# A change to a kernel

A Trainium2 kernel in raw Bass. Each change is traced through the code before it is run; then its result is given, and at the end why.

## The inputs

From the reference program:

~~~python
D_MODEL = 2048
BATCH = 1
SEQ = 512
DEPTH = 1
CHUNK = 64
D_RWKV = D_MODEL // 2
D_HGRN = D_MODEL - D_RWKV
RWKV_HEAD = 64
RWKV_HEADS = D_RWKV // RWKV_HEAD
DECAY_RANK = max(32, int(round(1.8 * D_RWKV ** 0.5 / 32)) * 32)
A_RANK = max(32, int(round(1.8 * D_RWKV ** 0.5 / 32)) * 32)
VRES_RANK = max(32, int(round(1.3 * D_RWKV ** 0.5 / 32)) * 32)
HGRN_EXPAND = 128
HGRN_HEADS = D_HGRN // HGRN_EXPAND
HGRN_HEAD_V = D_HGRN // HGRN_HEADS
RWKV_COLS = 4 * D_RWKV + DECAY_RANK + A_RANK
HGRN_COLS = 4 * D_HGRN
IN_COLS = RWKV_COLS + HGRN_COLS
ALPHA = (2 * DEPTH) ** 0.25
BETA = (8 * DEPTH) ** -0.25
LN_EPS = 1e-5
GN_EPS = 64e-5
RMS_EPS = 1e-5
LB_FLOOR = 1e-30
DEPTH_2 = 2
Q_BLOCK = 128
N_MIXERS = 2
EPS = 1e-6
A_HEADS = 16
A_NOPE = 128
A_ROPE = 64
A_QK = A_NOPE + A_ROPE
A_V = 128
A_Q_LORA = 512
A_KV_LORA = 512
A_WIDTH = A_HEADS * A_V
A_IN = A_Q_LORA + A_KV_LORA + A_ROPE + A_WIDTH
ROPE_THETA = 10000.0
B_HEADS = 8
B_HD = 128
B_V = 2 * B_HD
def setup_inputs(seed=0):
    out = dict(first_inputs(seed))
    for name, value in second_inputs(seed + 1).items():
        if name != "x":
            out[name + "_2"] = value
    return out
def setup_inputs(seed=0):
    import zlib
    import numpy as np
    out = dict(_drawn_inputs(seed))
    spreads = {}
    factors = {'w_decay_up': 8.0,
     'a0': 5.928,
     'k_k': 8.0,
     'k_a': 5.586,
     'ln_x_w': 5.898,
     'ln_x_b': 8.0,
     'g_norm_w': 4.612,
     'a_norm_2': 8.0,
     'a_q_norm_2': 8.0,
     'a_kv_norm_2': 8.0,
     'a_q_gain_2': 8.0,
     'a_k_gain_2': 8.0,
     'b_norm_2': 3.537,
     'b_q_gain_2': 6.818,
     'b_k_gain_2': 6.805,
     'b_lambda_q2_2': 11.087,
     'b_subln_2': 62.168,
     'b_lambda_k1_2': 4.473}
    for name, (base, spread) in spreads.items():
        noise = np.random.default_rng([zlib.crc32(name.encode()), seed]).standard_normal(out[name].shape)
        drawn = base * np.exp(spread * noise) if base else spread * noise
        out[name] = __import__('jax').numpy.asarray(drawn.astype(out[name].dtype))
    for name, factor in factors.items():
        out[name] = (out[name] * factor).astype(out[name].dtype)
    return out
~~~

## The kernel

This version passes the check below. Parts that the changes do not touch are left out, as marked.

~~~python
from contextlib import ExitStack
import numpy as np
import concourse.bass as bass
from concourse import mybir
ACT = mybir.ActivationFunctionType
ALU = mybir.AluOpType
AX = mybir.AxisListType
F32 = mybir.dt.float32
F32R = mybir.dt.float32r
I32 = mybir.dt.int32
P = 128
SEQ = 512
# ... lines 13 to 59 left out
for _name, _rows in (("ln_w", 16), ("ln_b", 16), ("a_norm", 16), ("b_norm", 16), ("q_norm", 4), ("kv_norm", 4),
                     ("q_nope", 1), ("q_rope", 1), ("k_nope", 1), ("k_rope", 1), ("b_q", 1), ("b_k", 1),
                     ("subln", 2), ("lq1", 1), ("lk1", 1), ("lq2", 1), ("lk2", 1)):
# ... lines 63 to 108 left out
        self.sem, self.order, self.at = sem, names.split(), 0
        self.n = len(self.order)
        assert len(set(self.order)) == self.n
    def done(self, name, turn=0):
        return turn * self.n + (self.order.index(name) + 2)
    def mark(self, name):
        assert self.order[self.at % self.n] == name, (self.order[self.at % self.n], name)
        self.at += 1
        return self.sem
    def so_far(self, turn=0):
        return turn * self.n + (self.at % self.n + 1)
    def after(self, turns=1):
# ... lines 121 to 135 left out
    def take(self, name, cols, dtype=F32):
        t = self.nc.alloc_sbuf_tensor_at(name, [P, cols], dtype, offset=self.at)
        self.at += -(-4 * cols // 32) * 32
        assert self.at <= self.end, (name, self.at - self.end)
        return t
# ... lines 141 to 151 left out
def build(nc, io):
    stack = ExitStack()
    with stack:
        sem = lambda name: stack.enter_context(nc.semaphore(name))
        steps_of = {"pe": [], "act": [], "dve": []}
        def steps(name, names):
            steps_of[name.split("_")[-1]].append(sem(name))
            return Steps(steps_of[name.split("_")[-1]][-1], names)
# ... lines 160 to 163 left out
        work = [stack.enter_context(nc.psum_tensor(f"work{b}", [P, 512], F32)) for b in range(4)]
# ... lines 165 to 245 left out
        def multiply(pe, out, w_h, w_l, a_h, a_l, start, stop):
            pe.matmul(out, w_h, a_h, start=start, stop=False)
            pe.matmul(out, w_h, a_l, start=False, stop=False)
            return pe.matmul(out, w_l, a_h, start=False, stop=stop)
        def project(pe, unit, tile, bank, parity=0):
            for h in range(2):
# ... lines 252 to 255 left out
                for k in range(UNIT_KB):
                    b = h * UNIT_KB + k
                    mm = multiply(pe, proj[bank][:, :], hi_v[:, s, k], lo_v[:, s, k], xh[:, b], xl[:, b],
# ... lines 259 to 264 left out
        def run(gen, parts=None):
            if parts is None:
                for _ in gen:
                    pass
            else:
                for _ in range(parts):
                    next(gen, None)
# ... lines 272 to 286 left out
        rows2_names = (("ln_w", "ln_w"), ("ln_b", "ln_b"), ("a_norm", "a_norm_2"), ("b_norm", "b_norm_2"),
                       ("q_norm", "a_q_norm_2"), ("kv_norm", "a_kv_norm_2"), ("b_q", "b_q_gain_2"),
                       ("b_k", "b_k_gain_2"), ("subln", "b_subln_2"), ("lq1", "b_lambda_q1_2"),
                       ("lk1", "b_lambda_k1_2"), ("lq2", "b_lambda_q2_2"), ("lk2", "b_lambda_k2_2"))
        const_dmas = [0]
        x_blocks = lambda v, n: v[:, 4 * (n % 4):4 * (n % 4) + 4, n // 4 * P:(n // 4 + 1) * P]
        def load_constants(sp):
# ... lines 294 to 296 left out
            for rows, table, names in ((rows1, R1, rows1_names), (rows2, R2, rows2_names)):
                for row, name in names:
                    r, n = table[row]
                    load(rows[r:r + n, :], io[name].rearrange("a (r c) -> (a r) c", c=P))
# ... lines 301 to 373 left out
        RSQRT = "half_bits guess rx rh rw rv ry sx sh out_"
        def rsqrt_steps(dve, steps, turn, scratch, y, w, out, tag=""):
# ... lines 376 to 411 left out
        def tagged(tag):
            return " ".join(tag + s for s in RSQRT.split())
# ... lines 414 to 417 left out
        PR_DVE = steps("prep_dve", "d_k s_k kx d_r s_r a lw kt km L rk Lx ss " + RSQRT + " rsx K kkn kka B ends A R")
        RW_PE = steps("rw_pe", "AB0 AB1 AK0 AK1 Vs Ks Bs T0 " + lv("Y{0} G{0} X{0}").replace(f" G{LEVELS[-1]}", "") + " " +
                      ch("AS{0} U{0} S{0} O{0}", NC_R - 1) + " AS7 U7 O7 back")
        RW_ACT = steps("rw_act", "tz Vs Ks Bs T0 " + " ".join(f"Sd{c}" for c in range(1, NC_R - 1)) + " gsq")
        RW_DVE = steps("rw_dve", "d_v s_v bv mB0 mB1 mK0 mK1 tt1 tt2 d_z s_z zz " + lv("Y{0} T{0} X{0}").replace(f" T{LEVELS[-1]}", "") + " " +
                       ch("AS{0} U{0} S{0}", NC_R - 1) + " AS7 U7 gmean gcen gvar gvar2 " + tagged("g_") +
# ... lines 424 to 452 left out
        HEADS = (slice(0, 64), slice(64, 128))
# ... lines 454 to 505 left out
        def rwkv_within_pe(pe, p):
# ... lines 507 to 509 left out
            for name, left, banks in (("AB", b_s, (3, 1)), ("AK", k_s, (0, 2))):
                for half in range(2):
# ... lines 512 to 516 left out
                    for c in range(4 * half, 4 * half + 4):
                        for hs in HEADS:
                            mm = pe.matmul(work[banks[half]][hs, (c % 4) * P:(c % 4 + 1) * P],
                                           left[hs, c * 64:(c + 1) * 64], ar[hs, c], start=True, stop=True)
# ... lines 521 to 523 left out
            for name, src, bank, free in (("Vs", sh[:, V_], 3, "mB0"), ("Ks", k_s, 1, "mB1"), ("Bs", b_s, 0, "mK0")):
                need(RW_DVE, free)
                hold()
                for c in range(NC_R):
                    for hs in HEADS:
                        mm = pe.matmul(work[bank][hs, c64(c)], src[hs, c64(c)], ident[hs, hs], start=True, stop=True)
# ... lines 530 to 533 left out
            for c in range(NC_R):
                for hs in HEADS:
                    mm = pe.matmul(work[2][hs, c64(c)], tri_t[hs, c64(c)], ident[hs, hs], start=True, stop=True)
# ... lines 537 to 539 left out
            for m in LEVELS:
# ... lines 541 to 543 left out
                for c in range(NC_R):
                    for hs in HEADS:
                        mm = pe.matmul(work[0][hs, c64(c)], nb[hs, c, 0], tri[hs, c64(c)], start=True, stop=True)
# ... lines 547 to 550 left out
                for c in range(NC_R if m < LEVELS[-1] else 0):
                    for hs in HEADS:
                        even, _ = halves(y_m[hs, c64(c)], m)
                        mm = pe.matmul(work[1][hs, c32(c)], tri_t[hs, c64(c)], even, start=True, stop=True)
                if m < LEVELS[-1]:
                    mm.then_inc(RW_PE.mark(f"G{m}"), 1)
                for c in range(NC_R):
                    for hs in HEADS:
                        _, odd = halves(tri_t[hs, c64(c)], m)
                        mm = pe.matmul(work[2][hs, c32(c)], y_m[hs, c64(c)], odd, start=True, stop=True)
                mm.then_inc(RW_PE.mark(f"X{m}"), 1)
                yield 2
        def rwkv_chunks_pe(pe, p, prep):
# ... lines 564 to 566 left out
            for c in range(NC_R):
# ... lines 568 to 570 left out
                if c:
                    need(RW_DVE, f"S{c - 1}")
                hold()
                for hs in HEADS:
                    if c:
                        pe.matmul(work[0][hs, 0:64], ar[hs, c, 0], st[hs, old], start=True, stop=False)
                    mm = pe.matmul(work[0][hs, 0:64], nk[hs, c, 0], v_t[hs, c64(c)], start=(c == 0), stop=True)
# ... lines 578 to 581 left out
                for hs in HEADS:
                    mm = pe.matmul(work[0][hs, 64:128], tri_t[hs, c64(c)], as_s[hs, :], start=True, stop=True)
# ... lines 584 to 587 left out
                if c < NC_R - 1:
                    for hs in HEADS:
                        pe.matmul(work[0][hs, 128:192], b_t[hs, c64(c)], u_s[hs, :], start=True, stop=False)
                        mm = pe.matmul(work[0][hs, 128:192], k_t[hs, c64(c)], v_t[hs, c64(c)], start=False, stop=True)
                    mm.then_inc(RW_PE.mark(f"S{c}"), 1)
                for hs in HEADS:
                    if c:
                        pe.matmul(work[3][hs, c64(c)], ar[hs, c, 1], st[hs, old], start=True, stop=False)
                    pe.matmul(work[3][hs, c64(c)], nb[hs, c, 1], u_s[hs, :], start=(c == 0), stop=False)
                    mm = pe.matmul(work[3][hs, c64(c)], nk[hs, c, 1], v_t[hs, c64(c)], start=False, stop=True)
# ... lines 598 to 602 left out
            for c in range(NC_R):
                for hs in HEADS:
                    mm = pe.matmul(work[0][hs, c64(c)], g_cen[hs, c64(c)], ident[hs, hs], start=True, stop=True)
# ... lines 606 to 652 left out
        def rwkv_chunks_act(act, p, prep):
            need = lambda steps, name: act.wait_ge(steps.sem, steps.done(name, p))
            need(RW_DVE, f"X{LEVELS[-1]}")
            for c in range(1, NC_R - 1):
                if c in PREP_ACT_BEFORE:
                    next(prep, None)
                need(RW_DVE, f"S{c - 1}")
# ... lines 660 to 753 left out
            done(dve.tensor_tensor(ar[:, :, 1, :], tokens(sh[:, R_], 64), tokens(e_inc, 64), ALU.mult), "R")
# ... lines 755 to 796 left out
        def rwkv_chunks_dve(dve, p, prep):
# ... lines 798 to 801 left out
            for c in range(NC_R):
# ... lines 803 to 813 left out
                need(RW_PE, f"S{c}")
                new = slice(((c + 1) % 2) * 64, ((c + 1) % 2) * 64 + 64)
                if c == 0:
                    done(dve.tensor_scalar(st[:, new], work[0][:, 128:192], ends[:, 0:1], None, ALU.mult), f"S{c}")
                else:
                    need(RW_ACT, f"Sd{c}")
                    need(RW_PE, f"O{c - 1}")
                    done(dve.scalar_tensor_tensor(st[:, new], work[0][:, 128:192], ends[:, c:c + 1], st_d[:, :],
                                                  ALU.mult, ALU.add), f"S{c}")
# ... lines 823 to 853 left out
        def out_half(pe, st_, i, j, h):
# ... lines 855 to 859 left out
            for k in range(UNIT_KB):
                b = h * UNIT_KB + k
                pe.wait_ge(st_.lo.sem, st_.lo.done(f"lo{b}"))
                mm = multiply(pe, proj[(st_.tile + j + 3) % 4][:, :], hi_v[:, s, k], lo_v[:, s, k],
# ... lines 864 to 905 left out
        hg_steps.append("m1 a1 S1 S2 S3 ms " + RSQRT + " o1 out")
# ... lines 907 to 940 left out
        def hgrn_mix_pe(pe, h):
# ... lines 942 to 971 left out
            for c in range(TB):
                cs = slice(c * P, (c + 1) * P)
                if c:
                    need(HG_DVE, f"S{c}")
# ... lines 976 to 1054 left out
        def hgrn_mix_dve(dve, h):
# ... lines 1056 to 1120 left out
            for c in range(1, TB):
# ... lines 1122 to 1125 left out
                else:
# ... lines 1127 to 1129 left out
                    done(dve.scalar_tensor_tensor(new, hst[:, ((c - 1) % 2) * P:((c - 1) % 2) * P + P],
                                                  t[6][:, c * P - 1:c * P], kv, ALU.mult, ALU.add), f"S{c}")
            need(HG_PE, "ss")
            done(dve.tensor_scalar(work[2][:, 16:20], work[2][:, 0:4], 1.0 / P, RMS_EPS, ALU.mult, ALU.add), "ms")
# ... lines 1134 to 1150 left out
        def rows_by_token(pe, bank, rows):
            pe.sem_inc(pe_waited, 1)
            for b in range(TB):
                mm = pe.transpose(bank[:, b * P:(b + 1) * P], rows[:, b * P:(b + 1) * P], ident)
# ... lines 1155 to 1246 left out
        k_rope = a6.take("k_rope", SEQ)
# ... lines 1248 to 1266 left out
        LN_DVE = steps("ln_dve", "e mm var pos mean zero " + RSQRT + " " +
                       " ".join(f"c{k} n{k}" + (f" lo{k - 1}" if k else "") for k in range(KB)) +
                       f" lo{KB - 1} " + kl("a{0}") + " ms " + tagged("r_"))
        POS = steps("pos_dve", "pos chunk chunk2 ccol ccol2 mk0 mk1 mk2 mk3 ang t n r1 r2 r3 r4 clip "
                    "t2 n2 q1 q2 q3 q4 shift clip2 gains kg k1 k2 k3")
# ... lines 1272 to 1327 left out
        def lat_act(act):
# ... lines 1329 to 1356 left out
            act.activation(g_tanh[0][:, :], k_rope[:, :], ACT.Square).then_inc(POS_ACT.mark("sqp"), 1)
# ... lines 1358 to 1370 left out
        def lat_dve(dve):
# ... lines 1372 to 1386 left out
            def low(k):
                dve.wait_ge(LN_ACT.sem, LN_ACT.done(f"hi{k}"))
                done(dve.scalar_tensor_tensor(xl[:, k], mix_v[:, k], p2("a_norm", k), xh[:, k].bitcast(F32),
                                              ALU.mult, ALU.subtract), f"lo{k}")
            for k in range(KB):
# ... lines 1392 to 1395 left out
                if k:
                    low(k - 1)
            low(KB - 1)
# ... lines 1399 to 1453 left out
            scaled(k_rope[:, :], U_KPE + 1, proj[BANK(T_KPE, 0)])
            dve.wait_ge(tile_free, T_KPE + 1)
            dve.wait_ge(gate_used, A_HEADS)
            ts("kg", n, k_rope[:, :], p2("k_rope"), float(A_QK ** 0.5), ALU.mult, ALU.mult)
            dve.wait_ge(POS_ACT.sem, POS_ACT.done("sqp"))
            chain()
            done(dve.tensor_tensor(k_rope[:, :], n, cos[:, :], ALU.mult), "k1")
            dve.wait_ge(POS_PE.sem, POS_PE.done("rot"))
            done(dve.tensor_tensor(posf, work[1][:, :], sin[:, :], ALU.mult), "k2")
            chain()
            done(dve.tensor_tensor(k_rope[:, :], k_rope[:, :], posf, ALU.add), "k3")
            def add_squares(k):
                dve.wait_ge(LN2_ACT.sem, LN2_ACT.done(f"sq{k}"))
                dve.wait_ge(LN2_DVE.sem, LN2_DVE.so_far())
                dve.tensor_tensor(lsq[0][:, :], lsq[0][:, :], lsq[1][:, :], ALU.add).then_inc(LN2_DVE.mark(f"a{k}"), 1)
            for k in range(LB):
                scaled(lat[:, k], U_LAT + 2 * k + 1, proj[BANK(T_LAT, k)])
                if k:
                    add_squares(k)
            latent_norm(dve, 0, "q")
            for k in range(LB, 2 * LB):
                scaled(lat[:, k], U_LAT + 2 * k + 1, proj[BANK(T_LAT, k)])
                if k > LB:
                    add_squares(k)
            stage_end(dve, 5, [(tile_free, T_LAT + 2 * LB), (POS.sem, POS.after())])
            for k in range(LB):
                latent_low(dve, k)
            latent_norm(dve, 1, "kv")
            for k in range(LB, 2 * LB):
                latent_low(dve, k)
        def token_rinv(dve, steps, sums):
            dve.wait_ge(steps.sem, steps.so_far())
            dve.tensor_scalar(work[0][:, 16:20], sums, 1.0 / D_MODEL, EPS, ALU.mult, ALU.add)\
               .then_inc(steps.mark("ms"), 1)
            rsqrt(dve, steps, 0, work[0][:, 16:24], n_small[:, 64:68], n_small[:, 32:36], n_small[:, 56:60], "r_")
        a7 = Arena(nc, x_start, o_start)
        lat_hi = tokens(a7.take("lat_hi", 2 * LB * SEQ, F32R)[:, :], SEQ)
        lat_lo = tokens(a7.take("lat_lo", 2 * LB * SEQ, F32R)[:, :], SEQ)
        mla_start = a7.at
        LN2_PE = steps("latn_pe", "s0 q_rstd s1 kv_rstd")
        LN2_ACT = steps("latn_act", " ".join(f"sq{k}" for k in range(2 * LB)) + " " +
                        " ".join(f"hi{k}" for k in range(2 * LB)))
        of_q = lambda text: " ".join(text.format(k) for k in range(LB))
        of_kv = lambda text: " ".join(text.format(k) for k in range(LB, 2 * LB))
        added = lambda x: " ".join(f"a{LB * x + k}" for k in range(1, LB)) + " "
        LN2_DVE = steps("latn_dve", added(0) + "q_ms " + tagged("q_") + " " + of_q("n{0}") + " " + added(1) +
                        of_q("lo{0}") + " kv_ms " + tagged("kv_") + " " + of_kv("n{0} ") + of_kv("lo{0}"))
        def latent_norm(dve, x, name):
            chain = lambda: dve.wait_ge(LN2_DVE.sem, LN2_DVE.so_far())
            done = lambda ins, step: ins.then_inc(LN2_DVE.mark(step), 1)
            dve.wait_ge(LN2_PE.sem, LN2_PE.done(f"s{x}"))
            dve.wait_ge(tile_free, T_LAT + LB * x + LB)
            chain()
            done(dve.tensor_scalar(work[2][:, 16:20], work[2][:, 0:4], 1.0 / A_LORA, EPS, ALU.mult, ALU.add), name + "_ms")
            rsqrt(dve, LN2_DVE, 0, work[2][:, 16:24], l_small[:, 0:4], l_small[:, 8:12], l_small[:, 4:8], name + "_")
            dve.wait_ge(LN2_PE.sem, LN2_PE.done(name + "_rstd"))
            for k in range(LB):
                done(dve.scalar_tensor_tensor(lat[:, LB * x + k], lat[:, LB * x + k], p2(name + "_norm", k), work[3][:, :],
                                              ALU.mult, ALU.mult), f"n{LB * x + k}")
        def latent_low(dve, k):
            dve.wait_ge(LN2_ACT.sem, LN2_ACT.done(f"hi{k}"))
            dve.tensor_tensor(lat_lo[:, k], lat[:, k], lat_hi[:, k].bitcast(F32), ALU.subtract)\
               .then_inc(LN2_DVE.mark(f"lo{k}"), 1)
        def lat_weights(sp):
            gates_at = 2 * A_LORA + A_ROPE
            out_weights(sp, GATES, a_w_in[:, gates_at:gates_at + D_MODEL])
            for h in range(2):
                slot = (U_KPE + h) % RAW_SLOTS
                src = a_w_in[h * 1024:(h + 1) * 1024, 2 * A_LORA:2 * A_LORA + A_ROPE]\
                    .rearrange("(k p) c -> p k c", p=P)
                load_unit(sp, U_KPE + h, slot, [(raw_v[:, slot, :, x * 64:x * 64 + 64], src) for x in range(2)])
            with sp.Fori(0, 2) as i:
                for j in range(LB):
                    column_units(sp, a_w_in, U_LAT + 8 * i, j, (LB * i + j) * P, U_LAT % RAW_SLOTS)
        HB = 2 * TB
        pipe = range(HB + 2)
        def piped(first, second, third, order=(0, 1, 2), n=HB):
            text = []
            for k in range(n + 2):
                for x in order:
                    if 0 <= k - x < n:
# ... lines 1535 to 1544 stand in the diff
            at = a8.at
            plain = a8.take(f"mla_{name}", SEQ)
            return plain, a8.over(f"mla_{name}_part", at, SEQ, F32R)[:, :]
# ... lines 1548 to 1558 stand in the diff
        m_small = a8.take("mla_small", 16 * 3)
        a8b = Arena(nc, lat_start, lat_start + 4 * 2 * LB * SEQ)
        m_vt = [a8b.take(f"mla_v_tok{h}", SEQ) for h in range(2)]
        m_sc = [a8b.take(f"mla_scores{n}", SEQ) for n in range(2)]
        m_e = [a8b.take(f"mla_exp{n}", SEQ) for n in range(2)]
        m_p = [a8b.take(f"mla_probs{n}", SEQ) for n in range(2)]
        m_pt = g_tanh
        LAT_OF = (0, 0, 0, LB, LB, LB, LB)
        UNIT_OF = (0, 0, 1, 2, 3, 2, 3)
        BLOCKS_OF = (range(0, 4), range(4, 8), range(0, 4), range(0, 8, 2), range(0, 8, 2),
                     range(1, 8, 2), range(1, 8, 2))
        def mla_weights(sp):
            q_up = io["a_w_q_up_2"].rearrange("a k c -> (a k) c")
            kv_up = io["a_w_kv_up_2"].rearrange("a k c -> (a k) c")
            with sp.Fori(0, A_HEADS // 2) as i:
                slot = lambda j: (U_MLA + j) % RAW_SLOTS
                cols = lambda w, c, n: w[:, bass.ds(c, n)].rearrange("(k p) c -> p k c", p=P)
                load_unit(sp, U_MLA + 4 * i, slot(0),
                          [(raw_v[:, slot(0), 4 * h:4 * h + 4], cols(q_up, (2 * i + h) * A_QK, A_NOPE))
                           for h in range(2)])
                load_unit(sp, U_MLA + 4 * i + 1, slot(1),
                          [(raw_v[:, slot(1), 0:4, h * 64:h * 64 + 64], cols(q_up, (2 * i + h) * A_QK + A_NOPE, A_ROPE))
                           for h in range(2)])
                for h in range(2):
                    at = slot(2 + h) * 1024
                    load_unit(sp, U_MLA + 4 * i + 2 + h, slot(2 + h),
                              [(raw[:, at + 512 * q:at + 512 * (q + 1)].rearrange("p (k c) -> p k c", k=2),
                                cols(kv_up[256 * q:256 * (q + 1), :], (2 * i + h) * 256, 256)) for q in range(2)])
        def mla_project(pe, i):
            unit, tile = U_MLA + 4 * i, T_MLA + 7 * i
            for j in range(7):
                pe.wait_ge(w_split, PIECES * (RAW_SLOTS + unit + UNIT_OF[j] + 1))
                pe.wait_ge(tile_free, tile + (j - 2 if j < 3 else j - 3))
                s = (U_MLA + UNIT_OF[j]) % SPLIT_SLOTS
                for n, k in enumerate(BLOCKS_OF[j]):
                    b = LAT_OF[j] + n
                    mm = multiply(pe, proj[j % 4][:, :], hi_v[:, s, k], lo_v[:, s, k], lat_hi[:, b], lat_lo[:, b],
                                  n == 0, n == LB - 1)
# ... lines 1597 to 1602 stand in the diff
            run(part, 5)
# ... lines 1604 to 1625 stand in the diff
              .then_inc(MA_PE.mark("rot"), 1)
            run(part, 2)
            run(part, 1)
            need(MA_ACT, "sq4")
            for h in range(2):
                row_sums(pe, work[2], h, m_sq[h][:, :], last=False)
            for h in range(2):
                row_sums(pe, work[2], 2 + h, m_sq[3 + h][:, :])
            for h in range(2):
                mm = row_sums(pe, work[2], h, m_sq[2][:, :], head_ones[:, 64 * h:64 * h + STRIP], first=False)
            mm.then_inc(MA_PE.mark("rows"), 1)
            run(part, 2)
            need(MA_ACT, "rows")
            rows_by_token(pe, work[2], m_e[0]).then_inc(MA_PE.mark("sums"), 1)
            run(part, 1)
            def v_by_tokens(h):
                pe.wait_ge(tile_free, T_MLA + 7 * p + 6 + h)
                for c in range(TB):
                    mm = pe.transpose(work[h][:, c * P:(c + 1) * P], m_vr[h][:, c * P:(c + 1) * P], ident)
                mm.then_inc(MA_PE.mark(f"vt{h}"), 1)
            v_by_tokens(0)
            run(part)
            need(MA_DVE, "out_")
            for h in range(2):
                token_values(pe, work[2 + h], m_small[:, 8 + 4 * h:12 + 4 * h]).then_inc(MA_PE.mark(f"inv{h}"), 1)
# ... lines 1651 to 1657 stand in the diff
                    qs = slice(b * P, (b + 1) * P)
                    if k < 2:
                        need(MA_ACT, f"vt{k}")
                        need(MA_DVE, "lkr0")
                    else:
                        need(MA_DVE, f"sc{k - 2}")
# ... lines 1664 to 1671 stand in the diff
                if 1 <= k <= HB:
                    need(MA_DVE, f"p{k - 1}")
                    if k >= 3:
                        need(MA_DVE, f"g{k - 3}")
                    for c in range(TB):
                        cs = slice(c * P, (c + 1) * P)
                        mm = pe.transpose(work[2 + (k - 1) % 2][:, cs], m_p[(k - 1) % 2][:, cs], ident)
                    mm.then_inc(MA_PE.mark(f"T{k - 1}"), 1)
                if k >= 2:
                    need(MA_ACT, f"pT{k - 2}")
                    h = (k - 2) // TB
                    for c in range(TB):
                        cs = slice(c * P, (c + 1) * P)
                        mm = pe.matmul(work[2 + k % 2][:, 0:P], m_vt[h][:, cs], m_pt[k % 2][:, cs],
                                       start=(c == 0), stop=(c == TB - 1))
                    mm.then_inc(MA_PE.mark(f"V{k - 2}"), 1)
        def mla_act(act):
            rope_square(act, 0)
            with act.Fori(0, A_HEADS // 2 - 1) as i:
                mla_heads_act(act, i)
                rope_square(act, i + 1)
            mla_heads_act(act, A_HEADS // 2 - 1)
            stage_end(act, 6, [(MA_ACT.sem, MA_ACT.after(A_HEADS // 2))])
        def rope_square(act, p):
            tile_done(act, U_MLA + 4 * p + 1)
            act.activation(m_sq[2][:, :], proj[2][:, :], ACT.Square).then_inc(MA_ACT.mark("sq2"), 1)
        def mla_heads_act(act, p):
            need = lambda steps, name: act.wait_ge(steps.sem, steps.done(name, p))
            for n, j, x in ((0, 0, m_q[0]), (1, 1, m_q[1]), (3, 3, m_k[0]), (4, 4, m_k[1])):
                act.wait_ge(tile_free, T_MLA + 7 * p + j + 1)
                act.activation(m_sq[n][:, :], x[:, :], ACT.Square).then_inc(MA_ACT.mark(f"sq{n}"), 1)
            need(MA_PE, "rows")
# ... lines 1704 to 1722 stand in the diff
                    act.activation(m_e[k % 2][:, :], m_sc[k % 2][:, :], ACT.Exp, bias=m_row[:, 2 + k % 2:3 + k % 2],
                                   scale=m_small[:, k:k + 1], accum_out=m_row[:, 4 + k % 2:5 + k % 2])\
                       .then_inc(MA_ACT.mark(f"e{k}"), 1)
                if 1 <= k <= HB:
                    need(MA_PE, f"T{k - 1}")
                    if k >= 3:
                        need(MA_PE, f"V{k - 3}")
                    act.activation(m_pt[(k - 1) % 2][:, :], work[2 + (k - 1) % 2][:, :], ACT.Copy)\
                       .then_inc(MA_ACT.mark(f"pT{k - 1}"), 1)
# ... lines 1732 to 1739 stand in the diff
            stage_end(dve, 6, [(MA_DVE.sem, MA_DVE.after(A_HEADS // 2)), (tile_free, T_MLA + 7 * (A_HEADS // 2))])
        def take_tile(dve, p, j):
            if j in (0, 3, 4):
                dve.wait_ge(mla_tile, 3 * p + (0, 3, 4).index(j) + 1)
            else:
                tile_done(dve, U_MLA + 4 * p + UNIT_OF[j])
            dst = (m_q[0], m_q[1], m_qg, m_k[0], m_k[1], m_vr[0], m_vr[1])[j][:, :]
            if j == 2:
                dve.wait_ge(MA_ACT.sem, MA_ACT.done("sq2", p))
                ins = dve.tensor_scalar(dst, proj[j][:, :], p2("q_rope"), None, ALU.mult)
            else:
                ins = dve.tensor_copy(dst, proj[j % 4][:, :])
            ins.then_inc(tile_free, 1)
        def take_q_and_k(dve, p):
            for j in range(4):
                take_tile(dve, p, j)
        def mla_heads_dve(dve, p, take_next):
            need = lambda steps, name: dve.wait_ge(steps.sem, steps.done(name, p))
            chain = lambda: dve.wait_ge(MA_DVE.sem, MA_DVE.so_far(p))
            done = lambda ins, name: ins.then_inc(MA_DVE.mark(name), 1)
            rs = m_small[:, 0:16]
            chain()
            take_tile(dve, p, 4)
            dve.wait_ge(tile_free, T_MLA + 7 * p + 3)
            done(dve.tensor_tensor(m_qr[:, :], m_qg[:, :], cos[:, :], ALU.mult), "qc")
            need(MA_PE, "rot")
            done(dve.tensor_tensor(m_tmp[:, :], work[3][:, :], sin[:, :], ALU.mult), "qs")
            chain()
            done(dve.tensor_tensor(m_qr[:, :], m_qr[:, :], m_tmp[:, :], ALU.add), "qrr")
            take_tile(dve, p, 5)
            need(MA_PE, "sums")
            chain()
            by_head = lambda v: v.rearrange("p (h b) -> p h b", h=2)
            done(dve.tensor_scalar(by_head(work[3][:, 0:8]), rows_in(work[2], 0, 2), A_QK * EPS, None, ALU.add), "ms")
            done(dve.scalar_tensor_tensor(by_head(work[3][:, 8:16]), rows_in(work[2], 2, 2), A_QK * EPS,
                                          repeat(ss_rope[:, 0:TB], 2), ALU.add, ALU.add), "msk")
            rsqrt(dve, MA_DVE, p, work[3][:, 0:32], m_small[:, 16:32], m_small[:, 32:48], rs)
            take_tile(dve, p, 6)
            dve.wait_ge(tile_free, T_MLA + 7 * p + 5)
            def low(out, x, high, name):
                need(MA_ACT, "h" + name)
                done(dve.tensor_tensor(out, x, high.bitcast(F32), ALU.subtract), "l" + name)
# ... lines 1782 to 1797 stand in the diff
                if 1 <= k <= HB:
                    n = (k - 1) % 2
                    need(MA_ACT, f"e{k - 1}")
                    done(dve.reciprocal(m_row[:, 6 + n:7 + n], m_row[:, 4 + n:5 + n]), f"rec{k - 1}")
                    if k >= 3:
                        need(MA_PE, f"T{k - 3}")
                    chain()
                    done(dve.tensor_scalar(m_p[n][:, :], m_e[n][:, :], m_row[:, 6 + n:7 + n], None, ALU.mult), f"p{k - 1}")
                if k < HB:
                    need(MA_PE, f"S{k}")
                    chain()
                    dve.sem_inc(dve_waited, 1)
                    done(dve.tensor_tensor_reduce(m_sc[k % 2][:, :], work[k % 2][:, :], masks[:, k % TB], 1.0, 2 * MASKED,
                                                  ALU.add, ALU.max, m_row[:, k % 2:k % 2 + 1]), f"sc{k}")
# ... lines 1812 to 1817 stand in the diff
                    low_k_rope(1)
                if k == HB + 1:
                    chain()
                    take_next()
                if k >= 2:
                    need(MA_PE, f"V{k - 2}")
                    h, b = (k - 2) // TB, (k - 2) % TB
                    out = mix2_v[:, bass.ds(2 * p + h, 1), b * P:(b + 1) * P].rearrange("p a t -> p (a t)")
                    done(dve.scalar_tensor_tensor(out, work[2 + k % 2][:, 0:P], 0.5, out, ALU.mult, ALU.mult), f"g{k - 2}")
        OUT2 = OutStage("out2", 7, U_OUT2, T_OUT2, mix2_v, xh, xl)
        h_squared = sem("h_squared")
        h_summed = sem("h_summed")
        h_all_summed = sem("h_all_summed")
        def add_tiles(dve, st_, group=None, group_used=None, after=lambda c: None):
            with dve.Fori(0, KB // 4) as i:
                if group_used:
                    dve.wait_ge(group_used.sem, group_used.after(i))
                for j in range(4):
                    c = 4 * i + j
                    tile_done(dve, out_last_unit(st_, i, j))
                    h = flat(mix_v[:, bass.ds(c, 1), :])
                    out = h if group is None else group[:, j]
                    dve.tensor_tensor(out, h, proj[(st_.tile + j + 3) % 4][:, :], ALU.add).then_inc(tile_free, 1)
                    after(c)
        def out2_pe(pe):
            run(out_first_halves(pe, OUT2))
            for j in range(4):
                run(out_half(pe, OUT2, 0, j, 1))
            with pe.Fori(1, KB // 4) as i:
                for h in range(2):
                    for j in range(4):
                        run(out_half(pe, OUT2, i, j, h))
            pe.wait_ge(h_summed, KB + 2)
            token_sums(pe, work[0], sq[1], lambda b: b).then_inc(h_all_summed, 1)
            stage_end(pe, 7, [(h_all_summed, 1)])
        def out2_act(act):
            out_split_act(act, OUT2, range(KB))
            with act.Fori(0, KB) as c:
                act.wait_ge(tile_free, T_OUT2 + c + 1)
                act.wait_ge(h_summed, c + 2)
                act.activation(sq[0][:, :], flat(mix_v[:, bass.ds(c, 1), :]), ACT.Square).then_inc(h_squared, 1)
            stage_end(act, 7, [(h_squared, KB)])
        def out2_dve(dve):
            out_split_dve(dve, OUT2, range(KB))
            dve.sem_inc(h_summed, 1)
            dve.memset(sq[1][:, :], 0.0).then_inc(h_summed, 1)
            def add_squares(c):
                dve.wait_ge(h_squared, c + 1)
                dve.wait_ge(h_summed, c + 2)
                dve.tensor_tensor(sq[1][:, :], sq[1][:, :], sq[0][:, :], ALU.add).then_inc(h_summed, 1)
            add_tiles(dve, OUT2, after=add_squares)
            stage_end(dve, 7, [(tile_free, T_OUT2 + KB), (OUT2.lo.sem, OUT2.lo.after()), (h_summed, KB + 2)])
        a11 = Arena(nc, mix2_end, nc.sbuf_usable_end)
        dq_at = a11.at
        d_q = [a11.take(f"diff_q{c}", SEQ) for c in range(2)]
        d_k = [a11.take(f"diff_k{c}", SEQ) for c in range(2)]
        dq_lo, dk_lo = ([a11.over(f"diff_{x}_lo{c}", dq_at + 4 * SEQ * (2 * n + c), SEQ, F32R) for c in range(2)]
                        for n, x in enumerate("qk"))
        dv_at = a11.at
        d_v = a11.take("diff_v", 2 * SEQ)
        dq_hi = [a11.over(f"diff_q_hi{c}", dv_at + 4 * SEQ * c, SEQ, F32R) for c in range(2)]
        dk_hi = [a11.take(f"diff_k_hi{c}", SEQ, F32R) for c in range(2)]
        d_vt = a11.take("diff_v_tok", 2 * SEQ)
        dist = tokens(a11.take("distances", TB * SEQ)[:, :], SEQ)
        d_sq_at = a11.at
        d_sq = [a11.take(f"diff_sq{n}", SEQ) for n in range(4)]
        d_sc = [a11.over(f"diff_scores{c}", d_sq_at + 4 * SEQ * c, SEQ) for c in range(2)]
        d_e = [a11.over(f"diff_exp{c}", d_sq_at + 4 * SEQ * (2 + c), SEQ) for c in range(2)]
        d_gt_at = a11.at
        d_gt = a11.take("diff_gate_tanh", SEQ)
        d_gr = a11.take("diff_gate_raw", SEQ)
        d_p = a11.over("diff_probs", d_gt_at, SEQ)
        d_pt = a11.over("diff_probs_keys", d_gt_at + 4 * SEQ, SEQ)
        d_small = a11.take("diff_small", 16 * 5)
        d_row = a11.take("diff_rows", 16)
        lam = a11.take("lambda", 8)
        d_r = a11.take("diff_rinv_all", SEQ)
        qk_gain = a11.take("qk_gain", 1)
        sub_gain = a11.take("sub_gain", 2)
        d_pos = nc.alloc_sbuf_tensor_at("diff_pos", [P, SEQ], F32, offset=d_sq_at)
# ... lines 1898 to 1903 left out
        dpiped = lambda *a: piped(*a, n=TB)
        NB_PE = steps("norm_b_pe", "rinv")
        NB_ACT = steps("norm_b_act", kl("hi{0}") + " rinv")
        NB_DVE = steps("norm_b_dve", kl("lo{0}") + " ms " + tagged("r_"))
# ... lines 1908 to 1912 left out
        DI_PE = steps("diff_pe", "rows sums vt0 vt1 inv0 inv1 " + dpiped("Sa{0} Sb{0}", "T{0}", "V{0}") + " osum oinv")
        DI_ACT = steps("diff_act", "sq0 sq1 sq2 sq3 rows vt0 vt1 hq0 hq1 t0 hk0 hk1 t1 " + dpiped("ea{0} eb{0}", "pT{0}", "o{0}") + " osq0 osq1")
        DI_DVE = steps("diff_dve", "ms " + RSQRT + " nsl lq0 lq1 gate0 k0 k1 lk0 lk1 gate1 " +
# ... lines 1916 to 1927 left out
        def diff_pe(pe):
# ... lines 1929 to 1942 left out
            with pe.Fori(1, B_HEADS) as i:
                part = diff_project(pe, i)
                used = 0
                for parts in diff_heads_pe(pe, i - 1):
                    run(part, 2 * parts)
                    used += 2 * parts
                run(part, 6 * KB - used)
# ... lines 1950 to 1955 left out
        def diff_scale_pe(pe, p, part):
# ... lines 1957 to 1959 left out
            need(DI_ACT, "sq3")
            for n in range(4):
                mm = row_sums(pe, work[2], n, d_sq[n][:, :])
            mm.then_inc(DI_PE.mark("rows"), 1)
            run(part, 2)
            need(DI_ACT, "rows")
# ... lines 1966 to 1976 left out
        def diff_heads_pe(pe, p):
            need = lambda steps, name: pe.wait_ge(steps.sem, steps.done(name, p))
            for k in dpipe:
                if k < TB:
                    qs = slice(k * P, (k + 1) * P)
                    for c, x in enumerate("ab"):
# ... lines 1983 to 1987 left out
                        multiply(pe, work[c][:, :], dq_hi[c][:, qs], dq_lo[c][:, qs], dk_hi[c][:, :], dk_lo[c][:, :],
                                 True, True).then_inc(DI_PE.mark(f"S{x}{k}"), 1)
                    yield 3
                if 1 <= k <= TB:
                    need(DI_DVE, f"p{k - 1}")
                    if k >= 2:
                        need(DI_ACT, f"pT{k - 2}")
# ... lines 1995 to 1999 left out
                if k >= 2:
                    need(DI_ACT, f"pT{k - 2}")
# ... lines 2002 to 2040 left out
        def diff_heads_act(act, p, before_scores=lambda: None):
# ... lines 2042 to 2046 left out
            need(DI_PE, "rows")
            act.activation(d_vt[:, 0:SEQ], work[2][:, :], ACT.Copy).then_inc(DI_ACT.mark("rows"), 1)
# ... lines 2049 to 2052 left out
            for c in range(2):
                act.activation(dq_hi[c][:, :], d_q[c][:, :], ACT.Copy).then_inc(DI_ACT.mark(f"hq{c}"), 1)
# ... lines 2055 to 2063 left out
            for k in dpipe:
# ... lines 2065 to 2072 left out
                if 1 <= k <= TB:
# ... lines 2074 to 2076 left out
                    act.activation(d_pt[:, :], work[2][:, :], ACT.Copy).then_inc(DI_ACT.mark(f"pT{k - 1}"), 1)
# ... lines 2078 to 2126 left out
        def diff_heads_dve(dve, p, before_scores=lambda: None):
# ... lines 2128 to 2132 left out
            def take(j, dst):
                chain()
                tile_done(dve, U_DIFF + 16 * p + 2 * j + 1)
                dve.tensor_tensor(dst, proj[BANK(T_DIFF, j)][:, :], d_r[:, :], ALU.mult).then_inc(tile_free, 1)
# ... lines 2137 to 2147 left out
            done(dve.tensor_scalar(work[3][:, 0:16].rearrange("p (n b) -> p n b", n=4), rows_in(work[2], 0, 4),
                                   B_HD * EPS, None, ALU.add), "ms")
# ... lines 2150 to 2153 left out
            def low(c, out, x, high, name):
                need(DI_ACT, f"h{name}{c}")
                done(dve.tensor_tensor(out[c][:, :], x[c][:, :], high[c][:, :].bitcast(F32), ALU.subtract), f"l{name}{c}")
            for c in range(2):
                low(c, dq_lo, d_q, dq_hi, "q")
# ... lines 2159 to 2163 left out
            for c in range(2):
                low(c, dk_lo, d_k, dk_hi, "k")
            take_gate(1)
            before_scores()
            for k in dpipe:
# ... lines 2169 to 2181 left out
                if k < TB:
                    for c, x in enumerate("ab"):
                        need(DI_PE, f"S{x}{k}")
# ... lines 2185 to 2285 left out
        def _(act):
# ... lines 2287 to 2292 left out
            mla_act(act)
# ... lines 2294 to 2297 left out
        def _(dve):
# ... lines 2299 to 2304 left out
            mla_dve(dve)
# ... lines 2306 to 2325 left out
~~~

## The check

Each version is built for the chip and then run in the instruction-level simulator with its race detector on. The run must end, and the outputs must be finite and agree with the reference within bounds. A version can fail by a data race, a semaphore race, a deadlock, NaN or inf, wrong values, a read of memory that it has not written, or a refusal by the build. The simulator fills memory that was never written with NaN and refuses most reads of bytes that still belong to an earlier tile.

## Change 1, to the kernel above

~~~diff
--- before.py
+++ after.py
@@ -1535,10 +1535,10 @@
                         text.append((first, second, third)[x].format(k - x))
             return " ".join(t for t in text if t)
         MA_PE = steps("mla_pe", "rot rows sums vt0 inv0 inv1 vt1 " + piped("S{0}", "T{0}", "V{0}"))
-        MA_ACT = steps("mla_act", "sq2 sq0 sq1 sq3 sq4 rows hq0 hq1 hqr vt0 vt1 hk0 hkr0 hk1 hkr1 " + piped("e{0}", "pT{0}", ""))
-        MA_DVE = steps("mla_dve", "qc qs qrr ms msk " + RSQRT + " lq0 lq1 lqr k0 kr0 lk0 lkr0 k1 kr1 " +
+        MA_ACT = steps("mla_act", "sq2 sq0 sq1 sq3 sq4 rows hq0 hqr0 hqr1 hq1 vt0 vt1 hk0 hkr0 hk1 hkr1 " + piped("e{0}", "pT{0}", ""))
+        MA_DVE = steps("mla_dve", "qc qs qrr ms msk " + RSQRT + " k0 kr0 lq0 lqr0 lk0 lkr0 k1 kr1 " +
                        piped("sc{0} nb{0}", "rec{0} p{0}", "g{0}", (1, 0, 2))
-                       .replace("nb1", "nb1 lk1").replace("nb2", "nb2 lkr1"))
+                       .replace("nb0", "nb0 lq1 lqr1").replace("nb1", "nb1 lk1").replace("nb2", "nb2 lkr1"))
         mla_tile = sem("mla_tile")
         a8 = Arena(nc, mla_start, o_start)
         def take_m(name):
@@ -1548,11 +1548,12 @@
         (m_q, q_lo), (m_k, k_lo) = (tuple(zip(*(take_m(f"{x}{h}") for h in range(2)))) for x in "qk")
         m_vr = [a8.take(f"mla_v{h}", SEQ) for h in range(2)]
         m_sq, sq_parts = zip(*(take_m(f"sq{n}") for n in range(5)))
-        q_hi, qr_hi, k_hi = sq_parts[0:2], sq_parts[2], sq_parts[3:5]
+        q_hi, k_hi = sq_parts[0:2], sq_parts[3:5]
         m_qg = a8.take("mla_q_rope_gained", SEQ)
-        m_qr, qr_lo = take_m("q_rope")
+        m_qr = a8.take("mla_q_rope", SEQ)
         m_kr = a8.take("mla_k_rope", SEQ)
-        m_tmp = a8.take("mla_tmp", SEQ)
+        m_tmp, tmp_part = take_m("tmp")
+        q_rope = (sq_parts[2], tmp_part)
         kr_hi = [a6.over(f"mla_k_rope_hi{h}", at, SEQ, F32R)[:, :] for h, at in enumerate((r_all_at, lat_sq_at))]
         kr_lo = [a6.over(f"mla_k_rope_lo{h}", raw_at + 4 * SEQ * h, SEQ, F32R)[:, :] for h in range(2)]
         kr_zeroed = sem("kr_zeroed")
@@ -1597,6 +1598,7 @@
                     if n == LB - 1:
                         mm.then_inc(mla_tile if j in (0, 3, 4) else w_used, 1)
                     yield
+        MLA_AHEAD = 18
         def mla_pe(pe):
             part = mla_project(pe, 0)
             pe.wait_ge(LN2_DVE.sem, LN2_DVE.done(f"lo{LB - 1}"))
@@ -1604,22 +1606,22 @@
             kv_rstd_pe(pe)
             run(part, 7)
             pe.wait_ge(LN2_DVE.sem, LN2_DVE.done(f"lo{2 * LB - 1}"))
-            run(part, 4)
+            run(part, 6)
             mla_scale_pe(pe, 0, part)
-            pe.wait_ge(kr_zeroed, 4)
+            pe.wait_ge(kr_zeroed, 2)
             with pe.Fori(1, A_HEADS // 2) as i:
                 part = mla_project(pe, i)
                 used = 0
                 for parts in mla_heads_pe(pe, i - 1):
                     run(part, parts)
                     used += parts
-                run(part, 16 - used)
+                run(part, MLA_AHEAD - used)
                 mla_scale_pe(pe, i, part)
             run(mla_heads_pe(pe, A_HEADS // 2 - 1))
             stage_end(pe, 6, [(MA_PE.sem, MA_PE.after(A_HEADS // 2))])
         def mla_scale_pe(pe, p, part):
             need = lambda steps, name: pe.wait_ge(steps.sem, steps.done(name, p))
-            run(part, 4)
+            run(part, 20 - MLA_AHEAD)
             pe.wait_ge(MA_DVE.sem, MA_DVE.after(p))
             pe.wait_ge(tile_free, T_MLA + 7 * p + 3)
             pe.matmul(work[3][:, :], common[:, C_ROT:C_ROT + P], m_qg[:, :], start=True, stop=True)\
@@ -1651,7 +1653,7 @@
             v_by_tokens(1)
         def mla_heads_pe(pe, p):
             need = lambda steps, name: pe.wait_ge(steps.sem, steps.done(name, p))
-            yield 4
+            yield 6
             for k in pipe:
                 if k < HB:
                     h, b = k // TB, k % TB
@@ -1664,8 +1666,9 @@
                     if k == TB:
                         need(MA_DVE, "lkr1")
                     multiply(pe, work[k % 2][:, :], q_hi[h][:, qs], q_lo[h][:, qs], k_hi[h], k_lo[h], True, False)
-                    multiply(pe, work[k % 2][:, :], qr_hi[:, qs], qr_lo[:, qs], kr_hi[h], kr_lo[h], False, True)\
-                        .then_inc(MA_PE.mark(f"S{k}"), 1)
+                    pe.matmul(work[k % 2][:, :], q_rope[h][:, qs], kr_hi[h], start=False, stop=False)
+                    pe.matmul(work[k % 2][:, :], q_rope[h][:, qs], kr_lo[h], start=False, stop=True)\
+                      .then_inc(MA_PE.mark(f"S{k}"), 1)
                     yield 1
                 else:
                     yield 2
@@ -1704,19 +1707,19 @@
             act.activation(m_e[0][:, :], work[2][:, :], ACT.Copy).then_inc(MA_ACT.mark("rows"), 1)
             high = lambda out, x, name: act.activation(out, x, ACT.Copy).then_inc(MA_ACT.mark(name), 1)
             need(MA_PE, "sums")
+            high(q_hi[0], m_q[0][:, :], "hq0")
+            need(MA_DVE, "qrr")
             for h in range(2):
-                high(q_hi[h], m_q[h][:, :], f"hq{h}")
-            need(MA_DVE, "qrr")
-            high(qr_hi, m_qr[:, :], "hqr")
+                high(q_rope[h][HEADS[h], :], m_qr[HEADS[h], :], f"hqr{h}")
+            high(q_hi[1], m_q[1][:, :], "hq1")
             for h in range(2):
                 need(MA_PE, f"vt{h}")
                 act.activation(m_vt[h][:, :], work[h][:, :], ACT.Copy).then_inc(MA_ACT.mark(f"vt{h}"), 1)
             for h in range(2):
-                hs = HEADS[h]
                 need(MA_DVE, f"k{h}")
                 high(k_hi[h], m_k[h][:, :], f"hk{h}")
                 need(MA_DVE, f"kr{h}")
-                high(kr_hi[h][hs, :], m_kr[hs, :], f"hkr{h}")
+                high(kr_hi[h], m_kr[:, :], f"hkr{h}")
             for k in pipe:
                 if k < HB:
                     need(MA_DVE, f"nb{k}")
@@ -1732,8 +1735,7 @@
         def mla_dve(dve):
             take_q_and_k(dve, 0)
             for h in range(2):
-                for part in (kr_hi[h], kr_lo[h]):
-                    dve.memset(part[HEADS[1 - h], :].bitcast(F32), 0.0).then_inc(kr_zeroed, 1)
+                dve.memset(kr_lo[h][HEADS[1 - h], :].bitcast(F32), 0.0).then_inc(kr_zeroed, 1)
             with dve.Fori(0, A_HEADS // 2 - 1) as p:
                 mla_heads_dve(dve, p, lambda: take_q_and_k(dve, p + 1))
             mla_heads_dve(dve, A_HEADS // 2 - 1, lambda: None)
@@ -1782,16 +1784,16 @@
             low_k = lambda h: low(k_lo[h], m_k[h][:, :], k_hi[h], f"k{h}")
             low_k_rope = lambda h: low(kr_lo[h][HEADS[h], :], m_kr[HEADS[h], :], kr_hi[h][HEADS[h], :],
                                         f"kr{h}")
+            low_q = lambda h: low(q_lo[h], m_q[h][:, :], q_hi[h], f"q{h}")
+            low_q_rope = lambda h: low(q_rope[h][HEADS[1 - h], :], m_qr[HEADS[h], :], q_rope[h][HEADS[h], :], f"qr{h}")
             for h in range(2):
-                low(q_lo[h], m_q[h][:, :], q_hi[h], f"q{h}")
-            low(qr_lo, m_qr[:, :], qr_hi, "qr")
-            for h in range(2):
-                hs = HEADS[h]
                 need(MA_PE, f"inv{h}")
                 done(dve.scalar_tensor_tensor(m_k[h][:, :], m_k[h][:, :], gains[:, 0:1], work[2 + h][:, :],
                                               ALU.mult, ALU.mult), f"k{h}")
-                done(dve.tensor_tensor(m_kr[hs, :], k_rope[hs, :], work[2 + h][hs, :], ALU.mult), f"kr{h}")
+                done(dve.tensor_tensor(m_kr[:, :], k_rope[:, :], work[2 + h][:, :], ALU.mult), f"kr{h}")
                 if h == 0:
+                    low_q(0)
+                    low_q_rope(0)
                     low_k(0)
                     low_k_rope(0)
             for k in pipe:
@@ -1812,6 +1814,9 @@
                     chain()
                     done(dve.scalar_tensor_tensor(m_row[:, 2 + k % 2:3 + k % 2], m_row[:, k % 2:k % 2 + 1], -1.0,
                                                   rs[:, k:k + 1], ALU.mult, ALU.mult), f"nb{k}")
+                if k == 0:
+                    low_q(1)
+                    low_q_rope(1)
                 if k == 1:
                     low_k(1)
                 if k == 2:
~~~

### Trace

1. Hunks in order.
 - 1535: step names. MA_ACT gets `hq0 hqr0 hqr1 hq1`; MA_DVE gets `k0 kr0 lq0 lqr0 lk0 lkr0 k1 kr1`, with `lq1 lqr1` after `nb0`.
 - 1548: `qr_hi` and `qr_lo` go. `m_qr` is plain; `tmp_part` overlays `m_tmp`; `q_rope = (sq_parts[2], tmp_part)`.
 - 1597, 1604: `MLA_AHEAD = 18`, `run(part, 6)`, `kr_zeroed` 2, `20 - MLA_AHEAD`.
 - 1651: first yield 6. 1664: two rope matmuls instead of three.
 - 1704: ACT order, packed `q_rope`, full-height `kr_hi`.
 - 1732: memsets only on `kr_lo`.
 - 1782, 1812: DVE lows moved; `m_kr` written on all partitions.

2. Names against marks, since `mark` asserts the order. ACT issues hq0, hqr0, hqr1, hq1, then vt0, vt1, hk0, hkr0, hk1, hkr1: equal to the string. DVE for h=0 issues k0, kr0, lq0, lqr0, lk0, lkr0; h=1 issues k1, kr1. In the pipe, trip k=0 with order (1,0,2) yields only `sc0 nb0`, extended by `lq1 lqr1`; the code at `if k == 0:` issues them after nb0. Trip 1 is `rec0 p0 sc1 nb1 lk1`; trip 2 ends in `nb2 lkr1` before g0, as the code has it. Each of nb0, nb1, nb2 occurs once. The strings match.

3. Arithmetic of the packed product. `q_rope[h]` holds hi on HEADS[h] and lo on HEADS[1-h]. Multiplied with `kr_hi[h]` it needs k rope on both halves. The KPE weight is loaded with `for x in range(2)` at columns 0 and 64, so rows 0..63 and 64..127 are copies; the old code used one half per head, so each half already had to be the key. `kr` multiplies by `work[2 + h][:, :]`, which k{h} also reads on all 128 partitions. The result is hi·khi + lo·khi. The second matmul, with `kr_lo[h]` zero on HEADS[1-h], gives hi·klo. Those are the three old products; values agree.

4. Accumulation flags in S{k}. `multiply(..., True, False)` opens with start in bank work[k%2]; the next two have start=False, the last stop=True and the increment. One group, one bank, so the first_mm rule on the Trainium skill's PSUM page is kept.

5. Are all bytes of the new operands written before S0? `need(MA_DVE, "lkr0")` at k<2: lqr0 and lq0 precede lkr0 in the list, and lkr0 waited for hkr0, which ACT marks after hqr0 and hq0. For head 1, `need(MA_DVE, "lkr1")` at k==TB=4 covers lq1 and lqr1, marked after nb0, and hq1, hqr1 through hkr1. `kr_hi[h]` needs no zeros now: `high(kr_hi[h], m_kr[:, :], ...)` fills it all. `kr_lo` zero halves: two memsets, two increments, `pe.wait_ge(kr_zeroed, 2)`. The count is right.

6. Does `tmp_part` get overwritten while live? The plain side is written by qs and read by qrr; ACT writes hqr1 after `need(MA_DVE, "qrr")`. For the next pair, qs waits `need(MA_PE, "rot")` of turn p+1, an increment that follows S7 of turn p in matmul order. The reads are over by then.

7. `sq_parts[2]`: row_sums reads m_sq[2] up to "rows"; hqr0 follows `need(MA_PE, "sums")`. ACT's next sq2 comes after e7 of this pair, which waited nb7, hence S7. Ordered on both sides.

8. `m_kr` is the new overlap: kr1 now overwrites what hkr0 and lkr0 read. hkr0 on ACT: low_k_rope(0) waits "hkr0" before kr1 is issued, so that read has ended. lkr0 on DVE reads m_kr[0:64] and kr1 writes it later, with k1 between and no chain. Is that write-after-read loose? The skill's engine queues make VectorE strict FIFO, and its stale-read warning concerns a read after a write; here the earlier instruction streams its input first, and a full 512-column k1 also sits between. This is the thinnest order in the change, but a later instruction's write reaching ahead of an earlier instruction's read is not supported by the page.

9. Reads after writes on the same engine: lkr0 reads m_kr from kr0, through hkr0, which waited kr0. lqr reads m_qr from qrr, through hqr. lq0 reads m_q[0], whose take was waited by ACT before sq0, ahead of hq0. lq1 likewise. Moving lq1 to trip 0 meets take_next only at k=9, after sc7 waited S7, the last reader of q_lo[1]. m_qr is rewritten by qc next turn, after ACT's hqr steps were waited for.

10. Legality of `low_q_rope`: inputs m_qr[HEADS[h]] and q_rope[h][HEADS[h]] start in one quadrant, so neither input is an is_A case of the VectorE page. The output starts 64 partitions away, on a 64-partition block at 0 or 64; that page's model lets an output's start quadrant stand apart from its inputs'. Inputs and output are on disjoint partitions. Output is F32R, as in the other lows. Space: the four SEQ takes are only re-typed, so a8 does not grow.

11. Projection count. mla_project yields 7·4 = 28. First pair: 5+7 = 12 (tiles 0..2 with the q latents), wait for lo7, then 6 gives 18. Scale adds 2 = 20, as before, then 2+1+2+1 = 26, then the rest. In the loop: 6, k=0..7 one each gives 14, k=8 gives 16, k=9 gives 18; `MLA_AHEAD - used` = 0.

12. Could running ahead deadlock? The first yield reaches blocks 4,5 of tile 1: it waits tile_free ≥ tile-1, i.e. tile 5 of the previous pair, and v_by_tokens(1) already waited for tile 6. At k=9 blocks 16,17 open tile 4 in proj[0], waiting tile_free ≥ tile+1, before V7 is issued. Does DVE free tile 0 without V7? DVE at k=8 does p7 (e7, T5) and g6 (V6, issued by PE at k=8). At k=9 it does chain, `take_next()`, whose j=0 waits mla_tile for a tile finished long ago; only afterwards `need(MA_PE, "V7")`. So tile 0 is freed, PE goes on, V7 issues. take j=2 waits sq2, which ACT reaches after pT7, needing T7 and V5, both issued. take j=3 needs tile 3, complete at 16 yields. No cycle.

13. Weights: tile 4 needs unit 3 split earlier than before. Units 0 and 1 have been released by tiles 1 and 2. The splitter and the slot constants are among the left-out lines, so only this can be said; with two or more split slots nothing in the printed lines holds unit 3 back.

14. ACT against DVE: ACT waits sums, qrr, vt0, vt1, k0, kr0, k1, kr1. DVE's k0 needs only inv0; lq0, lqr0 need ACT steps ahead of k0's wait. vt1 on PE follows inv1, which needs only "out_". Nothing circular.

15. Weighing. No fault was found on the printed lines. The riskiest access is kr1's overwrite of m_kr, closed for ACT by `need(MA_ACT, "h" + name)` in low_k_rope(0) and for DVE by queue order; second is the partition-shifted lqr output. The forecast is a pass.

Verdict before the run: it passes the check (chance of passing: 85 in 100).

### Result

The version failed with a data race.

~~~text
RaceCondition: Single-core race (core 0)
WRITE(mla_k_rope_179) without proper synchronization with prior op READ(mla_k_rope_179) which is DVE instruction #1704, but this WRITE is only synchronized with DVE instructions through #1700.
Prior Instruction I-12342 : DVE TensorTensor wait:S[mla_act]>=R[DVE_tmp_12339] out=[dt.float32r@mla_k_rope_lo0_184_set:[[512, 64], [1, 512]]] in=[dt.float32@mla_k_rope_179_set:[[512, 64], [1, 512]], dt.float32@mla_k_rope_hi0_182_set:[[512, 64], [1, 512]]] op=AluOpType.subtract  update:S[mla_dve]++1
Current Instruction I-12347 : DVE TensorTensor out=[dt.float32@mla_k_rope_179_set:[[512, 128], [1, 512]]] in=[dt.float32@k_rope_141_set:[[512, 128], [1, 512]], dt.float32@work3_set:[[512, 128], [1, 512]]] op=AluOpType.mult  update:S[mla_dve]++1
~~~

## Trying a fix

The message names a DVE read of `m_kr` on 64 partitions, instruction #1704, which is `lkr0`, and a 128-partition write, which is `kr1`. The write is ordered only after DVE through #1700. The order is kr0, lq0, lqr0, lk0, lkr0, so #1700 is kr0, known through ACT's `hkr0`, which waited for it. Between lkr0 and kr1 stand only k1 and its wait for `inv1`, which do not cover lkr0. The change set this off by writing `m_kr[:, :]` in place of `m_kr[hs, :]`: kr1 used to leave head 0's half alone. Step 8 met this pair and accepted queue order. A repair can make kr1 wait for lkr0's increment. A `chain()` directly before the write does so and keeps the full-height key. The next turn's kr0 already follows lkr1 through earlier chains.

~~~diff
--- before.py
+++ after.py
@@ -1791,4 +1791,5 @@
                 done(dve.scalar_tensor_tensor(m_k[h][:, :], m_k[h][:, :], gains[:, 0:1], work[2 + h][:, :],
                                               ALU.mult, ALU.mult), f"k{h}")
+                chain()
                 done(dve.tensor_tensor(m_kr[:, :], k_rope[:, :], work[2 + h][:, :], ALU.mult), f"kr{h}")
                 if h == 0:
~~~

Before kr1 the chain counts every step through k1, so lkr0's read has ended; before kr0 it only adds a wait for k0. Both waits name increments already issued on DVE, so no cycle can arise, and no step name or space changes. The remaining risk is a later fault that the race hid, in the head 1 lows or in the projection running further ahead, where some weight-splitting lines are left out. A pass is likely. Chance of passing: 86 in 100.

The patched version passed the check.

The run confirms the cause and shows no second fault in the simulator; the patched version was not run on a chip. The patch cures the fault and keeps the whole change, but it orders more than needed: `chain()` also makes `kr0` wait for `k0` and `kr1` for `k1`. Only `lkr0` had to be waited for. No other place needs mending on the printed lines.

## Why change 1 failed

The deciding rule is the message's: under this race detector, a write that follows a read on the same engine, here VectorE, needs a wait or an explicit drain that covers the read's completion. Before the change, disjoint partitions protected the pair: `lkr0` read partitions 0 to 63 and `kr1` wrote 64 to 127.

For a chip, the Trainium skill's VectorE page measures stale data for a read after a write with no wait between, and its PSUM page calls VectorE's queue strict FIFO. For this write after a read, with `k1` between, harm looks unlikely, but that is an inference.

The trace in hindsight. Step 8 found the exact pair and then dismissed it: "a later instruction's write reaching ahead of an earlier instruction's read is not supported by the page." That closed the step on the absence of a rule and took queue order as completion. The check has a race detector, and the code has a wait in such a pair: in `lat_dve`, "kg" reads `k_rope`, and `chain()` stands before that stage's "k1" rewrites it, though that `chain()` is also there for the read of `n`, which "kg" wrote.

Listing the waits between `lkr0` and `kr1` would have shown only `need(MA_PE, f"inv{h}")`, which does not depend on `lkr0`.

Step 15 repeats the error with "for DVE by queue order". What it says of ACT holds, and the recounts in step 11 agree with the code.

To carry over. When a write is widened from one head's partitions to all of them in a buffer both heads share, recheck every earlier read of the newly covered partitions. In raw Bass under this race detector, require a semaphore wait that covers that read's completion, even on the same engine, where an explicit drain between the two also serves.
